# A change to a kernel

A Trainium2 kernel in raw Bass. Each change is traced through the code before it is run; then its result is given, and at the end why.

## The inputs

From the reference program:

~~~python
D_MODEL = 1024
BATCH = 1
SEQ = 256
DEPTH = 2
CTX_LEN = 256
GRID_W = 64
HEAD_DIM = 64
ROPE_THETA = 10000.0
EPS = 1e-6
NEG_INF = -1e30
D_FF = 2816
N_BRANCH = 4
BRANCH_W = 256
WA_Q_HEADS = 4
WA_KV_HEADS = 2
WA_WINDOW = 128
WA_BLOCK = 128
NA_HEADS = 4
NA_ROWS = 8
NA_COLS = 16
NA_QCOLS = 16
NA_KCOLS = 32
GA_Q_HEADS = 4
GA_KV_HEADS = 2
GA_BLOCK = 128
SSM_HEADS = 4
SSM_HEAD_DIM = 64
SSM_GROUPS = 2
SSM_STATE = 128
SSM_CONV = 5
SSM_CHUNK = 128
SSM_INNER = SSM_HEADS * SSM_HEAD_DIM
SSM_CONV_CH = SSM_INNER + 2 * SSM_GROUPS * SSM_STATE
IN_SIZES = (WA_Q_HEADS * HEAD_DIM, WA_KV_HEADS * HEAD_DIM, WA_KV_HEADS * HEAD_DIM,
            NA_HEADS * HEAD_DIM, NA_HEADS * HEAD_DIM, NA_HEADS * HEAD_DIM,
            GA_Q_HEADS * HEAD_DIM, GA_KV_HEADS * HEAD_DIM, GA_KV_HEADS * HEAD_DIM,
            SSM_INNER, SSM_CONV_CH, 2 * SSM_HEADS,
            N_BRANCH * D_MODEL)
kernel_name = 'hybrid_flow_backbone'
~~~

The reference program's inputs, by name, type and shape:

~~~text
x: float32 [1, 256, 1024]
c: float32 [1, 1024]
ctx: float32 [1, 256, 1024]
c_ctx: float32 [1024]
w_mod: float32 [2, 1024, 9216]
b_mod: float32 [2, 9216]
norm_ffn1: float32 [2, 1024]
ffn1_w_gate: float32 [2, 1024, 2816]
ffn1_w_up: float32 [2, 1024, 2816]
ffn1_w_down: float32 [2, 2816, 1024]
norm_mix: float32 [2, 1024]
w_in: float32 [2, 1024, 6920]
b_gate: float32 [2, 4096]
attn_sink: float32 [2, 4]
na_rpb: float32 [2, 4, 15, 31]
qk_norm_q: float32 [2, 64]
qk_norm_k: float32 [2, 64]
ssm_conv_w: float32 [2, 5, 768]
ssm_conv_b: float32 [2, 768]
ssm_dt_bias: float32 [2, 2, 4]
ssm_a_log: float32 [2, 2, 4]
ssm_d: float32 [2, 4]
ssm_norm: float32 [2, 256]
w_branch: float32 [2, 4, 256, 1024]
w_out: float32 [2, 1024, 1024]
norm_ffn2: float32 [2, 1024]
ffn2_w_gate: float32 [2, 1024, 2816]
ffn2_w_up: float32 [2, 1024, 2816]
ffn2_w_down: float32 [2, 2816, 1024]
final_norm: float32 [1024]
~~~

## The kernel

This version passes the check below. Parts that the changes do not touch are left out, as marked.

~~~python
from contextlib import ExitStack
import numpy as np
import concourse.bass as bass
from concourse import mybir
F32 = mybir.dt.float32
F32R = mybir.dt.float32r
ALU = mybir.AluOpType
ACT = mybir.ActivationFunctionType
AX_X = mybir.AxisListType.X
P = 128
LAYERS = 2
D = 1024
DC = D // P
LAT, CTX = 256, 256
TOK = LAT + CTX
FF = 2816
HD = 64
# ... lines 18 to 20 left out
SCALE = HD ** -0.5
# ... lines 22 to 26 left out
MOD_CHUNKS = 9 * DC
# ... lines 28 to 32 left out
V_BMOD, V_NORM, V_BGATE = 0, 72, 96
# ... lines 34 to 86 left out
class Signal:
    def __init__(self, nc, ctx, name, values, by=1):
        self.sem = ctx.enter_context(nc.semaphore(name))
        self.name, self.values, self.by, self.count = name, values, by, 0
    def done(self, ins, step=None):
        ins.then_inc(self.sem, self.by)
        self.count += self.by
        self.values[self.name, step] = self.count
    def mark(self, step):
        self.values[self.name, step] = self.count
    def wait(self, eng, step):
        eng.wait_ge(self.sem, self.values.get((self.name, step), self.by))
class Unit:
    def __init__(self, kind, rows, dmas):
        self.kind, self.rows, self.dmas = kind, rows, dmas
# ... lines 102 to 121 stand in the diff
        unit.slot = u % SLOTS
        count[unit.slot] += 16 * unit.dmas
        unit.loaded = count[unit.slot]
        unit.product = products
        products += unit.kind == "product"
    return units, first
def build(nc, values, x, c, ctx_tokens, c_ctx, w_mod, b_mod, norm_ffn1, ffn1_w_gate, ffn1_w_up, ffn1_w_down,
# ... lines 129 to 131 left out
    units, first = plan_units()
    product_units = [u for u, unit in enumerate(units) if unit.kind == "product"]
    ffn_weights = {1: (ffn1_w_gate, ffn1_w_up, ffn1_w_down), 2: (ffn2_w_gate, ffn2_w_up, ffn2_w_down)}
    with ExitStack() as ctx:
        def sb(name, shape, dt=F32, where=ctx):
            return where.enter_context(nc.sbuf_tensor(name, shape, dt))
        def signal(name, by=1):
            return Signal(nc, ctx, name, values, by)
        X = sb("X", [P, DC, TOK])
        h_hi = sb("h_hi", [P, DC, TOK], F32R)
        h_lo = sb("h_lo", [P, DC, TOK], F32R)
        raw = [sb(f"raw{s}", [P, SLOT_ROWS, P]) for s in range(SLOTS)]
        w_hi = [sb(f"w_hi{s}", [P, SLOT_ROWS, P], F32R) for s in range(2)]
        w_lo = [sb(f"w_lo{s}", [P, SLOT_ROWS, P], F32R) for s in range(2)]
        cst = sb("cst", [P, CONSTS])
        vec1 = sb("vec1", [P, LAYERS, P])
# ... lines 148 to 154 stand in the diff
        wa = sb("wa", [P, 2, TOK])
        wb = sb("wb", [P, 2, TOK])
# ... lines 157 to 163 left out
        gatev = sb("gatev", [P, 3, DC, 2])
# ... lines 165 to 171 left out
        tokb = sb("tokb", [P, 4, 8])
# ... lines 173 to 178 left out
        with ExitStack() as region:
            inner_hi = sb("inner_hi", [P, 8, TOK], F32R, region)
            inner_lo = sb("inner_lo", [P, 8, TOK], F32R, region)
        with ExitStack() as region:
# ... lines 183 to 188 left out
            with ExitStack() as merge:
                y_hi = sb("y_hi", [P, 8, TOK], F32R, merge)
                y_lo = sb("y_lo", [P, 8, TOK], F32R, merge)
        with ExitStack() as region:
            x_in = sb("x_in", [P, 4, D], F32, region)
            pack1 = sb("pack1", [P, LAYERS, P], F32, region)
# ... lines 195 to 200 stand in the diff
            return cst[:, lo:hi]
        def chunk(c):
            return Q[:, QCHUNKS.index(c)] if c in QCHUNKS else K[:, KCHUNKS.index(c)]
        loaded = [ctx.enter_context(nc.semaphore(f"loaded{s}")) for s in range(SLOTS)]
        unit_done = ctx.enter_context(nc.semaphore("unit_done"))
        hi_made = ctx.enter_context(nc.semaphore("hi_made"))
        lo_made = ctx.enter_context(nc.semaphore("lo_made"))
        silu_done = ctx.enter_context(nc.semaphore("silu_done"))
        inner_made = ctx.enter_context(nc.semaphore("inner_made"))
        inner_hi_made = ctx.enter_context(nc.semaphore("inner_hi_made"))
        inner_lo_made = ctx.enter_context(nc.semaphore("inner_lo_made"))
        added = ctx.enter_context(nc.semaphore("added"))
# ... lines 213 to 219 stand in the diff
        bias_loads = signal("bias_loads", 16)
        rows_written = signal("rows_written", 16)
# ... lines 222 to 224 left out
        cond_ready = signal("cond_ready")
        vectors = signal("vectors")
# ... lines 227 to 234 left out
        dve_chain = signal("dve_chain")
# ... lines 236 to 263 left out
        y_made = signal("y_made")
        cleared = signal("cleared")
# ... lines 266 to 272 left out
        scores_flat = scores[:, :, :].rearrange("p a b -> p (a b)")
# ... lines 274 to 298 left out
        add_first = {}
# ... lines 300 to 305 left out
        def _(sp):
            def columns(w, l, col, rows=None, row0=0):
                v = w[l].rearrange("(c p) n -> p c n", p=P)
# ... lines 309 to 335 stand in the diff
                    src = bass.AP(row.tensor, row.offset, [[2 * NA_COLS - 1, 2 * ROWS - 1], [0, GRID_W], [1, P]])
                    rows_written.done(sp.dma_start(bias_rows[l, h], src), "all")
            start_loads.done(sp.dma_start(pack1[0:MOD_CHUNKS, :, :], b_mod.rearrange("l (r c) -> r l c", c=P)))
            for n, w in enumerate((norm_ffn1, norm_mix, norm_ffn2)):
                r = V_NORM + n * DC
# ... lines 341 to 359 left out
            for l in range(LAYERS):
                if l > 0:
                    y_made.wait(sp, (l - 1, 7))
# ... lines 363 to 366 left out
                if l == 0:
                    rows_written.wait(sp, "all")
                for h in range(4):
                    for qr in range(ROWS):
                        t, a = qr // 2, qr % 2
                        src = bass.AP(bias_rows.tensor, bias_rows[l, h, ROWS - 1 - qr, 0, NA_COLS - 1:NA_COLS].offset,
# ... lines 373 to 390 stand in the diff
                            merge_unit(k, 0, 0)
                        with sp.Fori(1, DC) as d:
                            for k in range(4):
                                merge_unit(k, d, d)
# ... lines 395 to 442 stand in the diff
                        before(k)
                    hi, lo = rhs(k)
                    pe.matmul(psum, w_hi[s][:, row0 + k, :], hi, start=(k == 0), stop=False)
                    pe.matmul(psum, w_hi[s][:, row0 + k, :], lo, start=False, stop=False)
                    mm = pe.matmul(psum, w_lo[s][:, row0 + k, :], hi, start=False, stop=(k == rows - 1))
                if signal_it:
                    mm.then_inc(unit_done, 1)
            def h_rhs(n):
                return lambda k: (h_hi[:, k, 0:n], h_lo[:, k, 0:n])
            def sum_squares(key, n):
                for k in range(DC):
# ... lines 454 to 468 stand in the diff
                u0, a0 = first["down", l, ffn, part], add_first[l, (ffn, part)]
                rows = PARTS[part][1]
                last = inner_first[l, ffn, part] + rows
# ... lines 472 to 478 stand in the diff
            for l in range(LAYERS):
                pe.transpose(bank[0][:, l * P:(l + 1) * P], pack1[:, l, :], const("ident"))
            for l in range(LAYERS):
                mm = pe.transpose(bank[0][:, 256 + l * PACK2:256 + (l + 1) * PACK2], pack2[:, l, :], const("ident")[0:PACK2, 0:PACK2])
            pe_start.done(mm, "packs")
            for k in range(DC):
                if k >= 3:
                    start_copied.wait(pe, ("x", k - 3))
                for t in range(4):
                    mm = pe.transpose(bank[1 + k % 3][:, t * P:(t + 1) * P], x_in[:, t, k * P:(k + 1) * P], const("ident"))
# ... lines 489 to 519 stand in the diff
                    pe.matmul(bank[4][0:8, :], wdt_hi[:, k, :], h_hi[:, k, :], start=(k == 0), stop=False)
                    pe.matmul(bank[4][0:8, :], wdt_hi[:, k, :], h_lo[:, k, :], start=False, stop=False)
# ... lines 522 to 557 left out
                def mix(job):
                    br, h, st, _ = tasks[2 * job]
# ... lines 560 to 660 left out
                for g in range(2):
                    squares.wait(pe, (l, "ssm", g))
                    mm = pe.matmul(bank[6][:, 0:n], const("ones"), wa[:, g, 0:n], start=(g == 0), stop=(g == 1))
# ... lines 664 to 687 stand in the diff
                for part in range(len(PARTS)):
                    up(l, 2, part, n)
                    down(l, 2, part, n)
# ... lines 691 to 699 left out
        def _(act):
            def squares_of(key, n, source):
                for k in range(DC):
                    source(k)
                    if k >= 2:
                        sums.wait(act, (key, k - 2))
                    squares.done(act.activation(wa[:, k % 2, 0:n], X[:, k, 0:n], ACT.Square), (key, k))
            def root(key, psum_signal, step, psum, dst, scale):
                psum_signal.wait(act, step)
                roots.done(act.activation(dst, psum, ACT.Sqrt, bias=eps_col[0:psum.shape[0], 0:1], scale=scale), key)
            def norm_block(l, which, n, a_last, mod_i):
                def ready(k):
                    if a_last is None:
                        if k == 0:
                            start_copied.wait(act, ("x", DC - 1))
                    else:
# ... lines 716 to 722 stand in the diff
                        h_made.wait(act, (l, which, k - 2))
                    for st in streams(n):
                        cols = slice(st * LAT, (st + 1) * LAT)
                        ins = act.activation(wb[:, k % 2, cols], wa[:, k % 2, cols], ACT.Identity,
                                             bias=mod[:, 3 * mod_i * DC + k, st:st + 1],
                                             scale=gain[:, mod_i, k, st:st + 1])
                        modulated.done(ins, (l, which, k))
                    modulated.wait(act, (l, which, k))
                    h_hi_made.done(act.activation(h_hi[:, k, 0:n], wb[:, k % 2, 0:n], ACT.Copy), (l, which, k))
# ... lines 732 to 754 stand in the diff
            cleared.wait(act, "all")
            pe_start.wait(act, "packs")
            act_link(act, act.activation(vec1[:, :, :], bank[0][:, 0:2 * P].rearrange("p (l r) -> p l r", l=LAYERS), ACT.Copy))
# ... lines 758 to 763 stand in the diff
                pe_start.wait(act, ("x", k))
                start_copied.done(act.activation(X[:, k, :], bank[1 + k % 3][:, :], ACT.Copy), ("x", k))
# ... lines 766 to 771 stand in the diff
                for part in range(len(PARTS)):
                    up(l, 1, part, TOK)
                    plain_splits(first["down", l, 1, part], DC)
                norm_block(l, "mix", TOK, add_first[l, (1, 2)], 1)
# ... lines 776 to 778 left out
                for c in range(IN_CHUNKS):
                    n = tokens(l, "q") if c in QCHUNKS or c >= SC_ else TOK
                    act.wait_ge(unit_done, u0 + c + 1)
# ... lines 782 to 831 left out
                for t in range(n_tasks + 2):
                    if t < n_tasks:
# ... lines 834 to 842 left out
                        ins = act.activation(probs[:, s, 0:nk], src, ACT.Exp, bias=smax[:, s, 1:2], scale=SCALE, accum_out=smax[:, s, 2:3])
# ... lines 844 to 846 left out
                    if 1 <= t <= n_tasks:
                        s = t - 1
                        _, _, st, qt = tasks[s]
# ... lines 850 to 857 left out
                for h in range(4):
# ... lines 859 to 866 left out
                    for i, s in enumerate((2, 3, 0, 1)):
                        st, j = s // 2, s % 2
                        step = 4 * h + i
# ... lines 870 to 884 left out
                for b, c in enumerate(QCHUNKS):
                    ssm_out.wait(act, (l, 1))
                    y_stored.wait(act, (l, n_tasks // 2 - 1))
# ... lines 888 to 903 stand in the diff
                    if k == 0:
                        act.wait_ge(unit_done, first["out", l])
                    h_hi_made.done(act.activation(h_hi[:, k, 0:n], Q[:, k, 0:n], ACT.Copy), (l, "merged", k))
                plain_splits(first["out", l], DC)
# ... lines 908 to 913 left out
            squares_of(("final", 0), LAT, lambda k: act.wait_ge(added, a_last + k + 1))
            root("final", sums, (("final", 0), DC - 1), bank[6][:, 0:LAT], rstd[:, 0:LAT], 1.0 / D)
            for t in range(2):
                for half in range(2):
                    pe_start.wait(act, ("out", t, half))
                    ins = act.activation(out_rows[:, t, half * 512:(half + 1) * 512], bank[2 * t + half][:, :], ACT.Copy)
                    start_copied.done(ins, ("out", t))
        @block.vector
        def _(dve):
            def link(ins):
                dve_link(dve, ins)
            def split_h(key, n, source, k):
                h_hi_made.wait(dve, (*key, k))
                h_made.done(dve.tensor_tensor(h_lo[:, k, 0:n], source, h_hi[:, k, 0:n].bitcast(F32), ALU.subtract), (*key, k))
            def norm_block(l, which, n):
                key = (l, which)
                roots.wait(dve, key)
                link(dve.reciprocal(rstd[:, 0:n], rstd[:, 0:n]))
                for k in range(DC + 1):
                    if k < DC:
                        if k >= 2:
                            modulated.wait(dve, (l, which, k - 2))
                        normed.done(dve.tensor_tensor(wa[:, k % 2, 0:n], X[:, k, 0:n], rstd[:, 0:n], ALU.mult), (l, which, k))
                    if k >= 1:
                        split_h(key, n, wb[:, (k - 1) % 2, 0:n], k - 1)
# ... lines 939 to 957 stand in the diff
                            dve.tensor_tensor(inner_lo[:, at_chunk, 0:n], wb[:, b:b + 1, 0:n],
                                              inner_hi[:, at_chunk, 0:n].bitcast(F32), ALU.subtract).then_inc(inner_lo_made, 1)
                turns(dve, PARTS[part][1] // 2, body)
            def add_block(l, name, u0, n, gate_i):
                for d in range(DC):
                    dve.wait_ge(unit_done, u0 + d + 1)
                    for st in streams(n):
                        cols = slice(st * LAT, (st + 1) * LAT)
                        ins = dve.scalar_tensor_tensor(out=X[:, d, cols], in0=bank[4 + d % 2][:, cols], scalar=gatev[:, gate_i, d, st:st + 1],
# ... lines 967 to 972 stand in the diff
                    for half in range(2):
                        rows = slice(half * HD, (half + 1) * HD)
                        head = 4 * l + 2 * g + half
                        ins = dve.tensor_copy(skip_w[rows, l, g:g + 1], skip_all[rows, head:head + 1])
            link(ins)
            for l in range(LAYERS):
                last_layer = l == LAYERS - 1
                nq = tokens(l, "q")
# ... lines 981 to 1005 stand in the diff
                u0 = first["in", l]
                for c in range(IN_CHUNKS):
                    split_lo(dve, units[u0 + c].product + 2)
# ... lines 1009 to 1028 left out
                for i, c in enumerate((AQ, AQ + 1, AK, CQ, CQ + 1, CK)):
# ... lines 1030 to 1033 left out
                    ins = dve.tensor_tensor(rstd[:, 0:LAT], bank[6 + i % 2][:, 0:LAT], const("ropes"), ALU.mult)
# ... lines 1035 to 1037 left out
                    ins = dve.tensor_tensor(lat, lat, rstd[:, 0:LAT], ALU.add)
                    prepared.done(ins, (l, "rope", i))
                    prepared.wait(dve, (l, "rope", i))
                for i in range(2):
                    ins = dve.memset(padded[i][:, :, 0:2], 0.0)
                    ins = dve.memset(padded[i][:, :, 2 + LAT:4 + LAT], 0.0)
                pads_cleared.done(ins, l)
                for i in range(6):
# ... lines 1046 to 1051 left out
                    for j in range(CONV):
                        src = padded[i % 2][:, 0:ns, j:j + LAT]
                        w = vec2[:, l, V_CONVW + 6 * j + i:V_CONVW + 6 * j + i + 1]
                        if j == 0:
                            ins = dve.tensor_scalar(acc, src, w, None, ALU.mult)
# ... lines 1057 to 1120 left out
                def weigh(h, i):
# ... lines 1122 to 1124 left out
                    step = 4 * h + i
# ... lines 1126 to 1156 left out
                for g in range(2):
                    ssm_out.done(dve.scalar_tensor_tensor(out=chunk(Z + g)[:, 0:nq], in0=chunk(Z + g)[:, 0:nq], scalar=vec2[:, l, V_SNORM + g:V_SNORM + g + 1],
                                                          in1=rstd[:, 0:nq], op0=ALU.mult, op1=ALU.mult), (l, g))
                for b, c in enumerate(QCHUNKS):
                    y_hi_made.wait(dve, (l, b))
                    y_made.done(dve.tensor_tensor(y_lo[:, b, 0:nq], chunk(c)[:, 0:nq], y_hi[:, b, 0:nq].bitcast(F32), ALU.subtract), (l, b))
# ... lines 1163 to 1172 stand in the diff
                        work = wb[:, k % 2:k % 2 + 1, 0:nq]
                        branch = bank[4 + k][:, 0:nq].unsqueeze(1)
                        gate = wa[:, k % 2:k % 2 + 1, 0:nq]
# ... lines 1176 to 1182 stand in the diff
                                dve.wait_ge(branch_added, d * 3 + (3 * l * DC + k - 1))
                            dve.tensor_tensor(merged, merged, work, ALU.add).then_inc(branch_added, 1)
                turns(dve, DC, merge_turn)
# ... lines 1186 to 1194 left out
            link(dve.reciprocal(rstd[:, 0:LAT], rstd[:, 0:LAT]))
            for k in range(DC):
                normed.done(dve.scalar_tensor_tensor(out=X[:, k, 0:LAT], in0=X[:, k, 0:LAT], scalar=vec2[:, 0, V_FIN + k:V_FIN + k + 1],
                                                     in1=rstd[:, 0:LAT], op0=ALU.mult, op1=ALU.mult), ("final", k))
        @block.gpsimd
# ... lines 1200 to 1206 stand in the diff
        'ffn2_w_up', 'ffn2_w_down', 'final_norm']
_OUTS = [((1, LAT, D), 'float32')]
def kernel(**inputs):
# ... lines 1210 to 1216 left out
    for _ in range(2):
        nc = _bacc.Bacc("TRN2", target_bir_lowering=False, num_devices=1)
        args = [nc.dram_tensor(n, a.shape, _mybir.dt.from_np(a.dtype), kind="ExternalInput").ap() for n, a in arrays.items()]
        for i, (shape, dtype) in enumerate(_OUTS):
            args.append(nc.dram_tensor(f"out_{i}_dram", shape, _mybir.dt.from_np(_np.dtype(dtype)), kind="ExternalOutput").ap())
# ... lines 1222 to 1224 left out
~~~

## The check

Each version is built for the chip and then run in the instruction-level simulator with its race detector on. The run must end, and the outputs must be finite and agree with the reference within bounds. A version can fail by a data race, a semaphore race, a deadlock, NaN or inf, wrong values, a read of memory that it has not written, or a refusal by the build. The simulator fills memory that was never written with NaN and refuses most reads of bytes that still belong to an earlier tile.

## Change 1, to the kernel above

~~~diff
--- before.py
+++ after.py
@@ -102,20 +102,30 @@
 SLOTS = 4
 SLOT_ROWS = 10
 PARTS = [(0, 8), (8, 8), (16, 6)]
+MOD_FIRST = 28
+MOD_AT = {(0, 1, 0): (0, 28), (0, 1, 1): (0, 44), (0, 1, 2): (0, 60),
+          (0, 2, 0): (1, 0), (0, 2, 1): (1, 16), (0, 2, 2): (1, 32),
+          (1, 1, 0): (1, 44), (1, 1, 2): (1, 60)}
+MOD_EARLY = 3 * DC
 def plan_units():
     units, first = [], {}
     def stage(name, n, kind, rows, dmas=1):
         first[name] = len(units)
         units.extend(Unit(kind, rows, dmas) for _ in range(n))
     for l in range(LAYERS):
-        stage(("mod", l), MOD_CHUNKS, "mod", DC)
+        if l == 0:
+            stage("mod", MOD_FIRST, "mod", DC)
         for ffn in (1, 2):
             if ffn == 2:
                 stage(("in", l), IN_CHUNKS, "product", DC)
                 stage(("merge", l), 4 * DC, "product", DC + 2, 2)
                 stage(("out", l), DC, "product", DC)
             for part, (_, n) in enumerate(PARTS):
-                stage(("up", l, ffn, part), 2 * n, "product", DC)
+                first["up", l, ffn, part] = len(units)
+                for _ in range(2 * n):
+                    if (l, ffn, part) in MOD_AT:
+                        units.append(Unit("mod", DC, 1))
+                    units.append(Unit("product", DC, 1))
                 stage(("down", l, ffn, part), DC, "product", n)
     count, products = [0] * SLOTS, 0
     for u, unit in enumerate(units):
@@ -148,7 +158,8 @@
         vec2 = sb("vec2", [P, LAYERS, PACK2])
         skip_all = sb("skip_all", [P, LAYERS * 4])
         skip_w = sb("skip_w", [P, LAYERS, 2])
-        cact = sb("cact", [P, DC, 2])
+        cact = sb("cact", [P, DC, 32])
+        mod_row = sb("mod_row", [P, TOK])
         mod = sb("mod", [P, MOD_CHUNKS, 2])
         gain = sb("gain", [P, 3, DC, 2])
         rstd = sb("rstd", [P, TOK])
@@ -195,6 +206,7 @@
             pack2 = sb("pack2", [PACK2, LAYERS, P], F32, region)
             out_rows = sb("out_rows", [P, 2, D], F32, region)
         bias_rows = nc.dram_tensor("bias_rows", (LAYERS, 4, 2 * ROWS - 1, GRID_W, P), F32, kind="Internal").ap()
+        mod_rows = nc.dram_tensor("mod_rows", (LAYERS, 2, 4, MOD_CHUNKS * P), F32, kind="Internal").ap()
         bank = [ctx.enter_context(nc.psum_tensor(f"bank{b}", [P, TOK], F32)) for b in range(8)]
         def const(name):
             lo, hi = CONST_COLS[name]
@@ -213,7 +225,10 @@
         gate_done = ctx.enter_context(nc.semaphore("gate_done"))
         gated = ctx.enter_context(nc.semaphore("gated"))
         branch_added = ctx.enter_context(nc.semaphore("branch_added"))
-        mod_done = ctx.enter_context(nc.semaphore("mod_done"))
+        mod_copied = ctx.enter_context(nc.semaphore("mod_copied"))
+        mod_stored = ctx.enter_context(nc.semaphore("mod_stored"))
+        mod_loads = signal("mod_loads", 16)
+        mod_turned = signal("mod_turned")
         start_loads = signal("start_loads", 16)
         pack_loads = signal("pack_loads", 16)
         layer_loads = signal("layer_loads", 16)
@@ -309,27 +324,27 @@
                 if rows is not None:
                     v = v[:, row0:row0 + rows, :]
                 return v[:, :, bass.ds(col, P)]
-            def load(u, i, period, *sources):
+            def load(u, i, per, *sources):
                 unit = units[u]
                 if u >= SLOTS or not isinstance(i, int):
                     old = units[u - SLOTS] if isinstance(i, int) else unit
                     if old.kind == "mod":
-                        sp.wait_ge(unit_done, u - SLOTS + 1 + i * period)
+                        sp.wait_ge(unit_done, u - SLOTS + 1 + i * per[0])
                     else:
-                        n = units[u - SLOTS].product if isinstance(i, int) else unit.product - SLOTS
-                        sp.wait_ge(lo_made, n + 1 + i * period)
+                        n = old.product if isinstance(i, int) else unit.product - SLOTS * per[1] // per[0]
+                        sp.wait_ge(lo_made, n + 1 + i * per[1])
                 for rows, src in sources:
                     sp.dma_start(raw[unit.slot][:, rows[0]:rows[1], :], src).then_inc(loaded[unit.slot], 16)
             def stage(u0, n, source):
                 for j in range(SLOTS):
-                    load(u0 + j, 0, 0, *source(j))
+                    load(u0 + j, 0, (0, 0), *source(j))
                 turns = (n - SLOTS) // SLOTS
                 if turns > 0:
                     with sp.Fori(1, turns + 1) as i:
                         for j in range(SLOTS):
-                            load(u0 + j, i, SLOTS, *source(i * SLOTS + j))
+                            load(u0 + j, i, (SLOTS, SLOTS), *source(i * SLOTS + j))
                 for j in range(SLOTS * (turns + 1), n):
-                    load(u0 + j, 0, 0, *source(j))
+                    load(u0 + j, 0, (0, 0), *source(j))
             for l in range(LAYERS):
                 for h in range(4):
                     row = na_rpb[l, h, NA_ROWS - ROWS, 0:1]
@@ -373,18 +388,15 @@
                                       [[P - 1, GRID_W], [GRID_W * P, ROWS], [1, GRID_W]])
                         bias_loads.done(sp.dma_start(
                             nbias[a * GRID_W:(a + 1) * GRID_W, h, t, :].rearrange("p (r c) -> p r c", r=ROWS), src), l)
-                stage(first["mod", l], MOD_CHUNKS, lambda j: [((0, DC), columns(w_mod, l, j * P))])
+                if l == 0:
+                    stage(first["mod"], MOD_FIRST, lambda j: [((0, DC), columns(w_mod, 0, j * P))])
                 for ffn in (1, 2):
                     wg, wu, wd = ffn_weights[ffn]
                     if ffn == 2:
                         stage(first["in", l], IN_CHUNKS, lambda j: [((0, DC), columns(w_in, l, j * P))])
-                        def gate_source(j):
-                            if isinstance(j, int):
-                                d, k = j // 4, j % 4
-                            return d, k
                         u0 = first["merge", l]
                         def merge_unit(k, d, i):
-                            load(u0 + k, i, SLOTS,
+                            load(u0 + k, i, (SLOTS, SLOTS) if not isinstance(i, int) else (0, 0),
                                  ((0, DC), columns(w_in, l, GATE_COL + k * D + d * P)),
                                  ((DC, DC + 2), w_branch[l, k].rearrange("(c p) n -> p c n", p=P)[:, :, bass.ds(d * P, P)]))
                         for k in range(4):
@@ -395,48 +407,60 @@
                         stage(first["out", l], DC, lambda j: [((0, DC), columns(w_out, l, j * P))])
                     for part, (c0, n) in enumerate(PARTS):
                         u0 = first["up", l, ffn, part]
-                        def pair(i, j, chunk_col, turn):
-                            w = (wg, wu)[j % 2]
-                            load(u0 + j, turn, SLOTS, ((0, DC), columns(w, l, chunk_col)))
-                        for j in range(SLOTS):
-                            pair(0, j, (c0 + j // 2) * P, 0)
+                        extra = MOD_AT.get((l, ffn, part))
+                        step = 2 if extra else 1
+                        def turn_loads(i, per):
+                            for j in range(4):
+                                if extra:
+                                    load(u0 + 2 * j, i, per, ((0, DC), columns(w_mod, extra[0], i * (4 * P) + (extra[1] + j) * P)))
+                                load(u0 + step * j + step - 1, i, per,
+                                     ((0, DC), columns((wg, wu)[j % 2], l, i * (2 * P) + (c0 + j // 2) * P)))
+                        turn_loads(0, (0, 0))
                         with sp.Fori(1, n // 2) as i:
-                            for j in range(SLOTS):
-                                pair(i, j, (i * 2 + c0 + j // 2) * P, i)
+                            turn_loads(i, (4 * step, 4))
                         stage(first["down", l, ffn, part], DC, lambda j: [((0, n), columns(wd, l, j * P, n, c0))])
             for t in range(2):
                 start_copied.wait(sp, ("out", t))
                 out_stored.done(sp.dma_start(out[0, t * P:(t + 1) * P, :], out_rows[:, t, :]), t)
             out_stored.wait(sp, 1)
-        def split_hi(act, n, i=0, period=0):
+        def split_hi(act, n, i=0, per=(0, 0)):
             if n >= len(product_units):
                 return
             unit = units[product_units[n]]
-            act.wait_ge(loaded[unit.slot], unit.loaded + i * (16 * unit.dmas * period // SLOTS))
+            act.wait_ge(loaded[unit.slot], unit.loaded + i * (16 * unit.dmas * per[0] // SLOTS))
             if n >= 2:
-                act.wait_ge(unit_done, product_units[n - 2] + 1 + i * period)
+                act.wait_ge(unit_done, product_units[n - 2] + 1 + i * per[0])
             act.activation(w_hi[n % 2][:, 0:unit.rows, :], raw[unit.slot][:, 0:unit.rows, :], ACT.Copy).then_inc(hi_made, 1)
-        def split_lo(dve, n, i=0, period=0):
+        def split_lo(dve, n, i=0, per=(0, 0)):
             if n >= len(product_units):
                 return
             unit = units[product_units[n]]
-            dve.wait_ge(hi_made, n + 1 + i * period)
+            dve.wait_ge(hi_made, n + 1 + i * per[1])
             dve.tensor_tensor(w_lo[n % 2][:, 0:unit.rows, :], raw[unit.slot][:, 0:unit.rows, :],
                               w_hi[n % 2][:, 0:unit.rows, :].bitcast(F32), ALU.subtract).then_inc(lo_made, 1)
         def turns(eng, n_turns, body):
-            body(0, 0)
+            body(0)
             if n_turns > 2:
                 with eng.Fori(1, n_turns - 1) as i:
-                    body(i, i)
+                    body(i)
             if n_turns > 1:
-                body(n_turns - 1, n_turns - 1)
-        def at(u0, j, i):
-            return (u0 + 4 * i + j, 0, 0) if isinstance(i, int) else (u0 + j, i, SLOTS)
+                body(n_turns - 1)
+        def at(u0, j, i, step=1):
+            j = step * j + step - 1
+            return (u0 + 4 * step * i + j, 0, (0, 0)) if isinstance(i, int) else (u0 + j, i, (4 * step, 4))
+        def step_of(l, ffn, part):
+            return 2 if (l, ffn, part) in MOD_AT else 1
+        mod_first = {"start": 0}
+        n_mod = MOD_FIRST // 4
+        for key in sorted(MOD_AT):
+            mod_first[key] = n_mod
+            n_mod += PARTS[key[2]][1] // 2
+        mod_first["end"] = n_mod
         @block.tensor
         def _(pe):
-            def product(u, i, period, psum, rows, rhs, before=None, row0=0, signal_it=True):
+            def product(u, i, per, psum, rows, rhs, before=None, row0=0, signal_it=True):
                 unit = units[u]
-                pe.wait_ge(lo_made, unit.product + 1 + i * period)
+                pe.wait_ge(lo_made, unit.product + 1 + i * per[1])
                 s = unit.product % 2
                 for k in range(rows):
                     if before:
@@ -454,15 +478,42 @@
                     squares.wait(pe, (key, k))
                     mm = pe.matmul(bank[6][:, 0:n], const("ones"), wa[:, k % 2, 0:n], start=(k == 0), stop=(k == DC - 1))
                     sums.done(mm, (key, k))
+            def modulation(u, i, per, j, m):
+                unit = units[u]
+                pe.wait_ge(loaded[unit.slot], unit.loaded + i * (16 * per[0] // SLOTS))
+                if j == 0 and m is not None:
+                    pe.wait_ge(mod_copied, m)
+                for k in range(DC):
+                    rows = slice(32 * (k % 4), 32 * (k % 4) + 32)
+                    mm = pe.matmul(bank[7][rows, j * P:(j + 1) * P], cact[:, k, :], raw[unit.slot][:, k, :],
+                                   start=(k < 4), stop=(k >= 4))
+                mm.then_inc(unit_done, 1)
+            def turn_modulation(l, half):
+                mod_loads.wait(pe, (l, half))
+                r0, r1 = ((0, MOD_EARLY), (MOD_EARLY, MOD_CHUNKS))[half]
+                n = r1 - r0
+                pe.wait_ge(mod_copied, MOD_FIRST // 4 if (l, half) == (0, 0) else mod_first[{(0, 1): (0, 2, 0), (1, 0): (1, 1, 0), (1, 1): "end"}[l, half]])
+                for s in range(2):
+                    for j in range(4):
+                        mm = pe.matmul(bank[7][:, s * MOD_CHUNKS + r0:s * MOD_CHUNKS + r1], scores_flat[0:n, (4 * s + j) * P:(4 * s + j + 1) * P],
+                                       const("ident")[0:n, 0:n], start=(j == 0), stop=(j == 3))
+                mod_turned.done(mm, (l, half))
             def up(l, ffn, part, n):
                 u0, c0 = first["up", l, ffn, part], inner_first[l, ffn, part]
-                def body(i, _):
+                step = step_of(l, ffn, part)
+                if (ffn, part) == (1, 0):
+                    vectors.wait(pe, (l, 0))
+                def body(i):
                     for j in range(4):
+                        if step == 2:
+                            u, ii, per = at(u0, j, i, 2)
+                            m0 = mod_first[l, ffn, part]
+                            modulation(u - 1, ii, per, j, i + m0)
                         if not (isinstance(i, int) and i == 0):
                             read = silu_done if j % 2 == 0 else inner_made
                             pe.wait_ge(read, i * 2 + (c0 + j // 2 - 1))
                         wait_h = part == 0 and isinstance(i, int) and i == 0 and j == 0
-                        product(*at(u0, j, i), bank[j][:, 0:n], DC, h_rhs(n),
+                        product(*at(u0, j, i, step), bank[j][:, 0:n], DC, h_rhs(n),
                                 (lambda k: h_made.wait(pe, (l, ffn, k))) if wait_h else None)
                 turns(pe, PARTS[part][1] // 2, body)
             def down(l, ffn, part, n):
@@ -472,7 +523,7 @@
                 for d in range(DC):
                     if a0 + d >= 2:
                         pe.wait_ge(added, a0 + d - 1)
-                    product(u0 + d, 0, 0, bank[4 + d % 2][:, 0:n], rows, lambda k: (inner_hi[:, k, 0:n], inner_lo[:, k, 0:n]),
+                    product(u0 + d, 0, (0, 0), bank[4 + d % 2][:, 0:n], rows, lambda k: (inner_hi[:, k, 0:n], inner_lo[:, k, 0:n]),
                             (lambda k: pe.wait_ge(inner_lo_made, last - rows + k + 1)) if d == 0 else None)
             start_loads.wait(pe, "all")
             pack_loads.wait(pe, "all")
@@ -489,31 +540,27 @@
                 pe_start.done(mm, ("x", k))
             for l in range(LAYERS):
                 last_layer = l == LAYERS - 1
-                u0 = first["mod", l]
-                cond_ready.wait(pe, "c")
-                if l > 0:
-                    y_made.wait(pe, (l - 1, 7))
-                def mod_turn(i, _):
-                    for j in range(4):
-                        u, ii, period = at(u0, j, i)
-                        unit = units[u]
-                        pe.wait_ge(loaded[unit.slot], unit.loaded + ii * 16)
-                        for k in range(DC):
-                            mm = pe.matmul(bank[7][:, bass.ds(i * 8 + 2 * j, 2)], raw[unit.slot][:, k, :], cact[:, k, :],
-                                           start=(k == 0), stop=(k == DC - 1))
-                        mm.then_inc(unit_done, 1)
-                turns(pe, MOD_CHUNKS // 4, mod_turn)
+                if l == 0:
+                    cond_ready.wait(pe, "c")
+                    cleared.wait(pe, "all")
+                    def mod_turn(i):
+                        for j in range(4):
+                            u, ii, per = at(first["mod"], j, i)
+                            modulation(u, ii, (4, 4) if per[0] else per, j, None if isinstance(i, int) and i == 0 else i)
+                    turns(pe, MOD_FIRST // 4, mod_turn)
+                turn_modulation(l, 0)
                 sum_squares((l, 1), TOK)
                 for part in range(len(PARTS)):
                     up(l, 1, part, TOK)
                     down(l, 1, part, TOK)
+                turn_modulation(l, 1)
                 sum_squares((l, "mix"), TOK)
                 u0 = first["in", l]
                 for c in range(IN_CHUNKS):
                     if c >= 4:
                         projected.wait(pe, (l, c - 4))
                     n = tokens(l, "q") if c in QCHUNKS or c >= SC_ else TOK
-                    product(u0 + c, 0, 0, bank[c % 4][:, 0:n], DC, h_rhs(n),
+                    product(u0 + c, 0, (0, 0), bank[c % 4][:, 0:n], DC, h_rhs(n),
                             (lambda k: h_made.wait(pe, (l, "mix", k))) if c == 0 else None)
                 prepared.wait(pe, (l, "wdt"))
                 for k in range(DC):
@@ -664,24 +711,24 @@
                 prep_done.done(mm, (l, "ssm"))
                 u0 = first["merge", l]
                 g0 = l * 4 * DC
-                def merge_turn(d, _):
+                def merge_turn(d):
                     straight = isinstance(d, int)
                     for k in range(4):
                         if not (straight and d == 0):
                             pe.wait_ge(gated, d * 4 + (g0 + k - 3))
-                        u, ii, period = at(u0, k, d)
+                        u, ii, per = at(u0, k, d)
                         if straight and d == 0 and k == 0:
                             y_made.wait(pe, (l, 7))
-                        product(u, ii, period, bank[4 + k][:, 0:n], 2, lambda c: (y_hi[:, 2 * k + c, 0:n], y_lo[:, 2 * k + c, 0:n]),
+                        product(u, ii, per, bank[4 + k][:, 0:n], 2, lambda c: (y_hi[:, 2 * k + c, 0:n], y_lo[:, 2 * k + c, 0:n]),
                                 row0=DC, signal_it=False)
-                        product(u, ii, period, bank[k][:, 0:n], DC, h_rhs(n))
+                        product(u, ii, per, bank[k][:, 0:n], DC, h_rhs(n))
                 turns(pe, DC, merge_turn)
                 u0, a0 = first["out", l], add_first[l, "out"]
                 for d in range(DC):
                     pe.wait_ge(added, a0 + d - 1)
                     if d == 0:
                         pe.wait_ge(gated, g0 + 4 * DC)
-                    product(u0 + d, 0, 0, bank[4 + d % 2][:, 0:n], DC, h_rhs(n),
+                    product(u0 + d, 0, (0, 0), bank[4 + d % 2][:, 0:n], DC, h_rhs(n),
                             (lambda k: h_made.wait(pe, (l, "merged", k))) if d == 0 else None)
                 n = tokens(l, "ffn2")
                 sum_squares((l, 2), n)
@@ -716,7 +763,7 @@
                         act.wait_ge(added, a_last + k + 1)
                 squares_of((l, which), n, ready)
                 root((l, which), sums, ((l, which), DC - 1), bank[6][:, 0:n], rstd[:, 0:n], 1.0 / D)
-                vectors.wait(act, l)
+                vectors.wait(act, (l, min(mod_i, 1)))
                 for k in range(DC):
                     normed.wait(act, (l, which, k))
                     if k >= 2:
@@ -732,23 +779,30 @@
             def up(l, ffn, part, n):
                 u0, c0 = first["up", l, ffn, part], inner_first[l, ffn, part]
                 n0 = units[u0].product
-                def body(i, _):
+                step = step_of(l, ffn, part)
+                def body(i):
                     straight = isinstance(i, int)
                     for j in range(4):
-                        _, ii, period = at(u0, j, i)
+                        _, ii, per = at(u0, j, i, step)
                         c = c0 + j // 2
                         if j % 2 == 0:
-                            act.wait_ge(unit_done, u0 + j + 1 + i * 4)
+                            act.wait_ge(unit_done, u0 + step * (j + 1) + i * (4 * step))
                             if not (straight and c + 2 * i < 2):
                                 act.wait_ge(inner_made, i * 2 + (c - 1))
                             act.activation(wa[:, (j // 2) % 2, 0:n], bank[j][:, 0:n], ACT.Silu).then_inc(silu_done, 1)
-                        s = n0 + j + 2 + (4 * i if straight else 0)
-                        split_hi(act, s, ii, period)
+                        split_hi(act, n0 + j + 2 + (4 * i if straight else 0), ii, per)
                         if j % 2 == 1:
                             act.wait_ge(inner_made, i * 2 + (c + 1))
                             act.activation(inner_hi[:, bass.ds(i * 2 + j // 2, 1), 0:n], wb[:, (j // 2) % 2:(j // 2) % 2 + 1, 0:n],
                                            ACT.Copy).then_inc(inner_hi_made, 1)
+                    if step == 2:
+                        copy_modulation(u0 + 7 + i * 8, i + mod_first[l, ffn, part])
                 turns(act, PARTS[part][1] // 2, body)
+            def copy_modulation(done, m):
+                act.wait_ge(unit_done, done)
+                if not (isinstance(m, int) and m == 0):
+                    act.wait_ge(mod_stored, m * 32)
+                act.activation(mod_row[:, :], bank[7][:, :], ACT.Copy).then_inc(mod_copied, 1)
             def plain_splits(u0, count):
                 for j in range(count):
                     split_hi(act, units[u0].product + j + 2)
@@ -758,6 +812,7 @@
             start_copied.done(act.activation(vec2[:, :, :], bank[0][:, 256:256 + 2 * PACK2].rearrange("p (l r) -> p l r", l=LAYERS),
                                              ACT.Copy), "packs")
             start_copied.wait(act, "packs")
+            cleared.wait(act, "all")
             act_link(act, act.activation(cact[:, :, 0], vec2[:, 0, V_C:V_C + DC], ACT.Silu))
             cond_ready.done(act.activation(cact[:, :, 1], vec2[:, 0, V_CC:V_CC + DC], ACT.Silu), "c")
             for k in range(DC):
@@ -766,6 +821,7 @@
             for l in range(LAYERS):
                 last_layer = l == LAYERS - 1
                 if l == 0:
+                    turns(act, MOD_FIRST // 4, lambda i: copy_modulation(first["mod"] + 4 + i * 4, i))
                     for s in range(2):
                         split_hi(act, s)
                 norm_block(l, 1, TOK, None if l == 0 else add_first[l - 1, (2, 2)], 0)
@@ -888,16 +944,16 @@
                     y_hi_made.done(act.activation(y_hi[:, b, 0:n], chunk(c)[:, 0:n], ACT.Copy), (l, b))
                 u0 = first["merge", l]
                 n0, g0 = units[u0].product, l * 4 * DC
-                def merge_turn(d, _):
+                def merge_turn(d):
                     straight = isinstance(d, int)
                     for k in range(4):
-                        _, ii, period = at(u0, k, d)
+                        _, ii, per = at(u0, k, d)
                         act.wait_ge(unit_done, u0 + k + 1 + d * 4)
                         if not (straight and d == 0 and k < 2):
                             act.wait_ge(gated, d * 4 + (g0 + k - 1))
                         act.activation(wa[:, k % 2, 0:n], bank[k][:, 0:n], ACT.Sigmoid,
                                        bias=vec1[:, l, bass.ds(d + (V_BGATE + k * DC), 1)]).then_inc(gate_done, 1)
-                        split_hi(act, n0 + k + 2 + (4 * d if straight else 0), ii, period)
+                        split_hi(act, n0 + k + 2 + (4 * d if straight else 0), ii, per)
                 turns(act, DC, merge_turn)
                 for k in range(DC):
                     act.wait_ge(branch_added, 3 * (l * DC + k + 1))
@@ -939,19 +995,20 @@
             def up(l, ffn, part, n):
                 u0, c0 = first["up", l, ffn, part], inner_first[l, ffn, part]
                 n0 = units[u0].product
-                def body(i, _):
+                step = step_of(l, ffn, part)
+                def body(i):
                     straight = isinstance(i, int)
                     for j in range(4):
-                        _, ii, period = at(u0, j, i)
+                        _, ii, per = at(u0, j, i, step)
                         c = c0 + j // 2
                         b = (j // 2) % 2
                         if j % 2 == 1:
-                            dve.wait_ge(unit_done, u0 + j + 1 + i * 4)
+                            dve.wait_ge(unit_done, u0 + step * (j + 1) + i * (4 * step))
                             dve.wait_ge(silu_done, i * 2 + (c + 1))
                             if not (straight and c + 2 * i < 2):
                                 dve.wait_ge(inner_lo_made, i * 2 + (c - 1))
                             dve.tensor_tensor(wb[:, b, 0:n], bank[j][:, 0:n], wa[:, b, 0:n], ALU.mult).then_inc(inner_made, 1)
-                        split_lo(dve, n0 + j + 2 + (4 * i if straight else 0), ii, period)
+                        split_lo(dve, n0 + j + 2 + (4 * i if straight else 0), ii, per)
                         if j % 2 == 1:
                             dve.wait_ge(inner_hi_made, i * 2 + (c + 1))
                             at_chunk = bass.ds(i * 2 + j // 2, 1)
@@ -967,6 +1024,23 @@
                                                        in1=X[:, d, cols], op0=ALU.mult, op1=ALU.add)
                     ins.then_inc(added, 1)
                     split_lo(dve, units[u0 + d].product + 2)
+            def modulation_vectors(l, half):
+                start_copied.wait(dve, "packs")
+                mod_turned.wait(dve, (l, half))
+                if l > 0 and half == 0:
+                    dve.wait_ge(added, add_first[l - 1, (2, 2)] + DC)
+                r0, r1 = ((0, MOD_EARLY), (MOD_EARLY, MOD_CHUNKS))[half]
+                for s in range(2):
+                    link(dve.tensor_tensor(mod[:, r0:r1, s], bank[7][:, s * MOD_CHUNKS + r0:s * MOD_CHUNKS + r1],
+                                           vec1[:, l, V_BMOD + r0:V_BMOD + r1], ALU.add))
+                for i in ((0,), (1, 2))[half]:
+                    for s in range(2):
+                        link(dve.scalar_tensor_tensor(out=gain[:, i, :, s], in0=mod[:, (3 * i + 1) * DC:(3 * i + 2) * DC, s], scalar=1.0,
+                                                      in1=vec1[:, l, V_NORM + i * DC:V_NORM + (i + 1) * DC], op0=ALU.add, op1=ALU.mult))
+                    ins = dve.tensor_scalar(gatev[:, i, :, :], mod[:, (3 * i + 2) * DC:(3 * i + 3) * DC, :],
+                                            1.0 if i == 1 else 0.5, None, ALU.mult)
+                vectors.done(ins, (l, half))
+                vectors.wait(dve, (l, half))
             start_loads.wait(dve, "all")
             for l in range(LAYERS):
                 for g in range(2):
@@ -981,25 +1055,12 @@
                 if l == 0:
                     for s in range(2):
                         split_lo(dve, s)
-                start_copied.wait(dve, "packs")
-                dve.wait_ge(unit_done, first["mod", l] + MOD_CHUNKS)
-                if l > 0:
-                    dve.wait_ge(added, add_first[l - 1, (2, 2)] + DC)
-                sums_by_chunk = bank[7][:, 0:2 * MOD_CHUNKS].rearrange("p (c s) -> p c s", s=2)
-                link(dve.tensor_tensor(mod[:, :, 0], sums_by_chunk[:, :, 0], vec1[:, l, V_BMOD:V_BMOD + MOD_CHUNKS], ALU.add))
-                link(dve.tensor_tensor(mod[:, :, 1], sums_by_chunk[:, :, 1], vec1[:, l, V_BMOD:V_BMOD + MOD_CHUNKS], ALU.add))
-                for i in range(3):
-                    for s in range(2):
-                        link(dve.scalar_tensor_tensor(out=gain[:, i, :, s], in0=mod[:, (3 * i + 1) * DC:(3 * i + 2) * DC, s], scalar=1.0,
-                                                      in1=vec1[:, l, V_NORM + i * DC:V_NORM + (i + 1) * DC], op0=ALU.add, op1=ALU.mult))
-                    ins = dve.tensor_scalar(gatev[:, i, :, :], mod[:, (3 * i + 2) * DC:(3 * i + 3) * DC, :],
-                                            1.0 if i == 1 else 0.5, None, ALU.mult)
-                vectors.done(ins, l)
-                vectors.wait(dve, l)
+                modulation_vectors(l, 0)
                 norm_block(l, 1, TOK)
                 for part in range(len(PARTS)):
                     up(l, 1, part, TOK)
                     add_block(l, (1, part), first["down", l, 1, part], TOK, 0)
+                modulation_vectors(l, 1)
                 norm_block(l, "mix", TOK)
                 act_prepared.wait(dve, (l, "wdt_hi"))
                 prepared.done(dve.tensor_tensor(wdt_lo[:, :, :], wdt_raw[:, :, :], wdt_hi[:, :, :].bitcast(F32), ALU.subtract), (l, "wdt"))
@@ -1163,10 +1224,10 @@
                 y_made.wait(dve, (l, 7))
                 u0 = first["merge", l]
                 n0, g0 = units[u0].product, l * 4 * DC
-                def merge_turn(d, _):
+                def merge_turn(d):
                     straight = isinstance(d, int)
                     for k in range(4):
-                        _, ii, period = at(u0, k, d)
+                        _, ii, per = at(u0, k, d)
                         dve.wait_ge(unit_done, u0 + k + 1 + d * 4)
                         dve.wait_ge(gate_done, d * 4 + (g0 + k + 1))
                         merged = Q[:, bass.ds(d, 1), 0:nq]
@@ -1176,7 +1237,7 @@
                         if k == 1 and not (straight and d == 0):
                             dve.wait_ge(branch_added, d * 3 + 3 * l * DC)
                         dve.tensor_tensor(merged if k == 0 else work, gate, branch, ALU.mult).then_inc(gated, 1)
-                        split_lo(dve, n0 + k + 2 + (4 * d if straight else 0), ii, period)
+                        split_lo(dve, n0 + k + 2 + (4 * d if straight else 0), ii, per)
                         if k > 0:
                             dve.wait_ge(gated, d * 4 + (g0 + k + 1))
                             if k > 1:
@@ -1200,7 +1261,34 @@
         def _(pool):
             pool.memset(eps_col[:, :], EPS)
             pool.memset(tokf[:, :, :], 0.0)
-            cleared.done(pool.memset(tokb[:, :, :], 0.0), "all")
+            pool.memset(tokb[:, :, :], 0.0)
+            cleared.done(pool.memset(cact[:, :, :], 0.0), "all")
+            def store_modulation(l, chunk0, m):
+                pool.wait_ge(mod_copied, m + 1)
+                for s in range(2):
+                    pool.dma_start(mod_rows[l, s, :, bass.ds(chunk0 * P, 4 * P)], mod_row[s::32, :]).then_inc(mod_stored, 16)
+            def load_modulation(l, half, m):
+                pool.wait_ge(mod_stored, 32 * m)
+                r0, r1 = ((0, MOD_EARLY), (MOD_EARLY, MOD_CHUNKS))[half]
+                if half == 1:
+                    mod_turned.wait(pool, (l, 0))
+                elif l > 0:
+                    y_made.wait(pool, (l - 1, 7))
+                mod_loads.done(pool.dma_start(scores_flat[0:r1 - r0, :].rearrange("r (q c) -> r q c", c=P),
+                                              mod_rows[l].rearrange("s j (r c) -> r (s j) c", c=P)[r0:r1]), (l, half))
+            with pool.Fori(0, MOD_FIRST // 4) as i:
+                store_modulation(0, i * 4, i)
+            load_modulation(0, 0, MOD_FIRST // 4)
+            for key in sorted(MOD_AT):
+                l, chunk0 = MOD_AT[key]
+                if key == (0, 2, 0):
+                    load_modulation(0, 1, mod_first[key])
+                if key == (1, 1, 0):
+                    load_modulation(1, 0, mod_first[key])
+                m0 = mod_first[key]
+                with pool.Fori(0, PARTS[key[2]][1] // 2) as i:
+                    store_modulation(l, i * 4 + chunk0, i + m0)
+            load_modulation(1, 1, mod_first["end"])
 _INS = ['x', 'c', 'ctx', 'c_ctx', 'w_mod', 'b_mod', 'norm_ffn1', 'ffn1_w_gate', 'ffn1_w_up', 'ffn1_w_down',
         'norm_mix', 'w_in', 'b_gate', 'attn_sink', 'na_rpb', 'qk_norm_q', 'qk_norm_k', 'ssm_conv_w', 'ssm_conv_b',
         'ssm_dt_bias', 'ssm_a_log', 'ssm_d', 'ssm_norm', 'w_branch', 'w_out', 'norm_ffn2', 'ffn2_w_gate',
~~~

### Trace

1. Hunks in order.
 - `plan_units`: 28 "mod" units first. The other 116 alternate with products inside eight up stages (`MOD_AT`).
 - Buffers: `cact` goes to [P, 8, 32], `mod_row` [P, 512] is new, and so is DRAM `mod_rows`.
 - Semaphores `mod_copied`, `mod_stored`, `mod_loads`, `mod_turned` replace `mod_done`.
 - SP: `load` takes a pair `per` of (units, products) per turn; `turn_loads` issues mod and product loads.
 - `split_hi`, `split_lo`, `at`, `turns`, `mod_first` are re-derived for step 1 or 2.
 - PE: `modulation` and `turn_modulation` on bank 7; `up` takes mod units; the old mod loop goes, with its `y_made` wait.
 - ACT: `copy_modulation`, and `vectors` keyed by half. DVE: `modulation_vectors(l, half)`. Merge edits rename the period.
 - Pool: memset of `cact`, stores to `mod_rows`, loads into `scores_flat`.

2. Does `MOD_AT` cover every chunk? Layer 0: 0 to 27 at the start, then 16, 16 and 12 from 28, 44, 60, reaching 72. Layer 1: 0, 16, 32 (12 chunks, to 44), then 44 (16) and 60 (12), reaching 72. Turns: 7+4+4+3+4+4+3+4+3 = 36, times 4 = 144 chunks. Sorted keys match execution order, giving `mod_first` 7, 11, 15, 18, 22, 26, 29, 33, end 36.

3. Slot reuse with step 2. The first such up stage starts at unit 28: mods 28, 30, 32, 34 and products 29, 31, 33, 35. A load of unit 32 waits `unit_done` >= 29; one of 33 waits for product 0, `lo_made` >= 1. In the Fori, the mod at u0+2j waits u-4+1+8i. A product uses `unit.product - SLOTS * per[1] // per[0]` = product-2, plus 4i: exactly the unit four earlier. `unit_done` counts both kinds in PE order, so an index plus one is the count.

4. Loaded counts: a step 2 turn puts two units in each slot, and `16 * per[0] // SLOTS` = 32 per turn. For step 1 it is 16; merge with two DMAs gives 32. The last trip uses real indices through `at(u0, j, i, 2)`, u0+8i+2j+1, whose mod is u-1. Each slot is reloaded only after its prior consumer signals, so no load can overtake an earlier count.

5. Can PE, ACT and SP lock each other? In one turn ACT at j=2 waits product j=2, then `split_hi(n0+4)` needs unit u0+9. SP first loads u0+8, needing mod j=2, which PE already ran before product j=2. At j=3, `split_hi(n0+5)` needs u0+11, behind u0+10, needing mod j=3 (u0+6). PE runs that before product j=3, which ACT needs anyway. Then `copy_modulation(u0 + 7 + i * 8, ...)` waits for that same mod. PE's next j=0 waits `mod_copied` >= m0+i+1, which this copy supplies. At the start, the seventh copy waits `unit_done` 28 and the first split follows. No cycle appears.

6. Could the four quadrants destroy one another's sums? k=0..3 write partitions 0, 32, 64, 96 with start, and k=4..7 add. The Trainium skill's PSUM page says a start clears bits over the bank times the written 32-partition quadrants, so start k=1 leaves quadrant 0's bit set for k=4. Group j=1 clears bits of finished j=0 columns but not the data. M=32 at these partitions is a legal column tile by the TensorE page. All 512 columns and 128 partitions are written before ACT copies.

7. Who initialises the 32 columns of `cact`? Pool memsets all of it, then raises `cleared`. ACT waits that before writing columns 0 and 1, and PE waits both `cond_ready` and `cleared`. Zero columns produce finite zeros in the unused rows.

8. `mod_row` reuse: copy m waits `mod_stored` >= 32m; store m waits `mod_copied` >= m+1 and issues two DMAs of 16. Since copy m+1 cannot run before both land, at most 32(m+1) has been issued when ACT waits for that value. For m=0 nothing is needed. `mod_row[s::32, :]` takes rows s, s+32, s+64, s+96, stepping in dim 0. The destination is [4, 512]: shapes agree.

9. DRAM reload: `load_modulation` waits 32m with every earlier store counted. (0,0) needs chunks 0 to 23, stored by m=7. (0,1) uses m=18. (1,0) uses 29 and (1,1) uses 36. The dims s and j merge with stride 9216, giving [r, 8, 128] against `scores_flat` of eight groups. The declaration of `scores` is left out, so its width and its region are not judged from a printed line.

10. Reuse of `scores_flat`: half 1 waits `mod_turned(l,0)`, the last reader. Layer 1 half 0 waits `y_made(0,7)`, after attention. Attention's own writes follow h of "mix", which follows `vectors(l,1)`, which follows the turning. If `scores` shared bytes with `inner_hi`, load (0,1) could meet down's reads; no printed line places it there.

11. Transposition: rows 0:n of 128 columns are stationary, `ident[0:n, 0:n]` is moving, four j accumulate. Output is [128, n] at column s*72+r0, with n 24 or 48. DVE reads those same columns into `mod[:, r0:r1, s]`. Splitting K into k and k+4 per quadrant and summing four rows gives the full contraction.

12. Bank 7 after the turning: DVE reads it, and is PE held back? In `up`, part 0 of ffn 1 has `vectors.wait(pe, (l, 0))`, before the first modulation. After half 1, DVE reads before its norm, and the in projection waits `h_made` of "mix" before rope can use bank 7. In ffn2 of layer 0 the first modulation precedes the `h_made` wait. Merge's bank 7 readers are covered by `pe.wait_ge(gated, g0 + 4 * DC)` earlier on PE. Turning also waits `mod_copied`, covering ACT.

13. Half dependencies: half 0 writes `mod` 0 to 23, gain 0, gate 0. Half 1 writes 24 to 71, gains 1, 2 and gates 1, 2. ACT waits `(l, min(mod_i, 1))`, matching. Layer 1 half 0 waits the final `added`, so layer 0's readers have ended. ffn1's add uses gate 0, ready from half 0.

14. Space: `cact` grows 960 bytes and `mod_row` adds 2048, 3008 bytes per partition. The total cannot be formed since many declarations are left out.

15. Weighing: no printed line yields a certain fault. The riskiest new access is the modulation write into bank 7 right after DVE's read of the turned vectors, closed by `vectors.wait(pe, (l, 0))`. Remaining doubt is the placement of `scores` and the SBUF total. The forecast is that the version passes.

Verdict before the run: it passes the check (chance of passing: 77 in 100).

### Result

The version passed the check.

## Why change 1 passed

A near version failed with a data race:

~~~text
PsumBankConflict: PSUM bank conflict (core 0): PE WRITE(bank7) and the earlier DVE READ(bank7) both use PSUM bank 7, partitions 0-31, and nothing orders them: the earlier instruction is DVE instruction #12 and engine PE is only synchronized with DVE instructions through #0.
Prior Instruction I-16340 : DVE TensorTensor wait:S[dve_chain]>=2 out=[dt.float32@mod_set+1:[[144, 128], [2, 24]]] in=[dt.float32@bank7_set+72:[[512, 128], [1, 24]], dt.float32@vec1_set:[[256, 128], [1, 24]]] op=AluOpType.add  update:S[dve_chain]++1
[cut]
~~~

From that version to this one:

~~~diff
--- before.py
+++ after.py
@@ -502,4 +502,6 @@
                 u0, c0 = first["up", l, ffn, part], inner_first[l, ffn, part]
                 step = step_of(l, ffn, part)
+                if (ffn, part) == (1, 0):
+                    vectors.wait(pe, (l, 0))
                 def body(i):
                     for j in range(4):
~~~

Bank 7 holds the transposed modulation vectors while DVE adds biases, and PE reuses it at once. For `(0, 1, 0)` in `MOD_AT`, PE runs `turn_modulation(0, 0)`, then `sum_squares` in bank 6, then the first `modulation`. That call's other waits do not cover DVE's read. `loaded` concerns weights, and `mod_copied >= 7` is already met by the seven start copies. `h_made` is waited only in the product after it.

In `up`, `vectors.wait(pe, (l, 0))` closes this: DVE raises `vectors` after `modulation_vectors(l, 0)` has read both column groups. Layer 1 has the same shape through `(1, 1, 0)`.

The near version lacked only that wait. Its message names a DVE add reading `bank7_set+72`, 24 columns, with output `mod_set+1`: this fits s = 1, half 0, layer 0. The PE write in partitions 0-31 is likely the `k = 0` matmul of the first modulation; the message does not identify it further. The code supplies the missing order, and the message states the rule applied: PE and DVE accesses to one bank and its partitions must be ordered. The Trainium skill's PSUM page gives the same rule by bank and quadrant. A chip run of the near version was not run.

The trace in hindsight. The forecast was right. Step 12 decided it, quoting the wait that the near version lacked, and step 15 named the same access as the riskiest. Recounted: 7+4+4+3+4+4+3+4+3 = 36 turns and 144 chunks, and 960 + 2048 = 3008 bytes. Steps 9, 10 and 14 rested in part on left-out lines: the shape and placement of `scores`, its attention writers, and the SBUF total. Step 12's clearance of bank 7 after rope also leans on left-out lines. The pass settles the build's space question and shows no conflict over `scores_flat` in the simulator; it settles nothing about the chip.

To carry over. When matmuls are interleaved into a stage that follows a PSUM result read by DVE, check that PE waits for that reader before its first write to the same bank; waits on weight loads, ACT copies or a later product do not by themselves supply that order.
